# A change to a kernel

A Trainium2 kernel in Tile. Each change is traced through the code before it is run; then its result is given, and at the end why.

## The inputs

From the reference program:

~~~python
D_MODEL = 1024
BATCH = 1
SEQ = 128
DEPTH = 1
DEC_BATCH = 1
DEC_SEQ = 128
PAST_LEN = 128
GRID_W = 64
D_INNER = 2 * D_MODEL
HEAD_DIM = 64
N_HEADS = D_INNER // HEAD_DIM
N_GROUPS = 8
HEADS_PER_GROUP = N_HEADS // N_GROUPS
D_STATE = 128
SSM_CONV = 5
CHUNK = 128
D_XBC = D_INNER + 2 * N_GROUPS * D_STATE
D_CONF = D_MODEL
CONF_KERNEL = 31
N_EXPERTS = 32
TOP_K = 4
D_EXPERT = D_MODEL
SWIGLU_LIMIT = 7.0
SWIGLU_ALPHA = 1.702
D_IN_PROJ = D_INNER + D_XBC + 2 * N_HEADS + 2 * D_CONF + 2 * D_MODEL
EPS = 1e-6
kernel_name = "hybrid_ssd_conformer_moe_diffusion_step"
~~~

The reference program's inputs, by name, type and shape:

~~~text
x_prompt: float32 [1, 128, 1024]
x_sample: float32 [1, 128, 1024]
state_ssm: float32 [1, 1, 2, 32, 64, 128]
c: float32 [1, 1024]
c_ctx: float32 [1024]
w_ada: float32 [1, 1024, 6144]
b_ada: float32 [1, 6144]
norm_mix: float32 [1, 1024]
norm_ffn: float32 [1, 1024]
w_in: float32 [1, 1024, 10304]
ssm_conv_w: float32 [1, 5, 4096]
ssm_conv_b: float32 [1, 4096]
dt_bias: float32 [1, 2, 32]
a_log: float32 [1, 2, 32]
d_skip: float32 [1, 32]
ssm_norm_w: float32 [1, 2048]
w_ssd_out: float32 [1, 2048, 1024]
conf_dw_w: float32 [1, 31, 1024]
conf_dw_b: float32 [1, 1024]
conf_ln_w: float32 [1, 1024]
conf_ln_b: float32 [1, 1024]
w_conf_out: float32 [1, 1024, 1024]
b_conf_out: float32 [1, 1024]
b_gate: float32 [1, 2048]
w_o: float32 [1, 1024, 1024]
w_router: float32 [1, 1024, 32]
b_router: float32 [1, 32]
w_gu: float32 [1, 32, 1024, 2048]
b_gu: float32 [1, 32, 2048]
w_down: float32 [1, 32, 1024, 1024]
b_down: float32 [1, 32, 1024]
norm_final: float32 [1024]
~~~

## The kernel

This version passes the check below. Parts that the changes do not touch are left out, as marked.

~~~python
from contextlib import ExitStack
import numpy as np
import concourse.bass as bass
import concourse.tile as tile
from concourse import mybir
from concourse._compat import with_exitstack
F32 = mybir.dt.float32
F32R = mybir.dt.float32r
BF16 = mybir.dt.bfloat16
I32 = mybir.dt.int32
U32 = mybir.dt.uint32
AF = mybir.ActivationFunctionType
ALU = mybir.AluOpType
PSUM = bass.MemoryType.PSUM
P = 128
D = 1024
KC = D // P
T = 256
NG = 8
NE = 32
# ... lines 21 to 31 stand in the diff
_n = 0
for _name, _w in _SEGS:
# ... lines 34 to 40 stand in the diff
def hybrid_step(ctx, tc, A):
    nc = tc.nc
    V, S, G, PE = nc.vector, nc.scalar, nc.gpsimd, nc.tensor
    con = ctx.enter_context(tc.tile_pool(name="con", bufs=1))
    wk = ctx.enter_context(tc.tile_pool(name="wk", bufs=1))
    keep = ctx.enter_context(tc.tile_pool(name="keep", bufs=1))
    mixer = ctx.enter_context(ExitStack())
    mc = mixer.enter_context(tc.tile_pool(name="mc", bufs=1))
    big = mixer.enter_context(tc.tile_pool(name="big", bufs=1))
    stg = mixer.enter_context(tc.tile_pool(name="stg", bufs=1))
    late_p = mixer.enter_context(tc.tile_pool(name="late", bufs=1))
    phase = mixer.enter_context(ExitStack())
    s1 = phase.enter_context(tc.tile_pool(name="s1", bufs=1))
    ps = ctx.enter_context(tc.tile_pool(name="ps", bufs=1, space=PSUM))
    def bank(tag, name, bufs):
        return ps.tile([P, 512], F32, name=name, tag=tag, bufs=bufs)
    def piece(tag, name, src, shape, pool=None):
        t = (pool or big).tile(shape, F32, name=name, tag=tag)
# ... lines 59 to 77 stand in the diff
    nring = [0]
    def ring():
        t = f"r{nring[0] % 2}"
# ... lines 81 to 87 stand in the diff
    V.tensor_scalar(ident, jp, 0.0, None, op0=ALU.is_equal)
    m_ge = mc.tile([P, P], F32, name="m_ge")
    V.tensor_scalar(m_ge, jp, 0.0, None, op0=ALU.is_ge)
    m_le = mc.tile([P, P], F32, name="m_le")
    V.tensor_scalar(m_le, jp, 0.0, None, op0=ALU.is_le)
    r_gt = mc.tile([P, P], F32R, name="r_gt")
    V.tensor_scalar(r_gt, jp, 0.0, None, op0=ALU.is_gt)
    r_lt = mc.tile([P, P], F32R, name="r_lt")
    V.tensor_scalar(r_lt, jp, 0.0, None, op0=ALU.is_lt)
    iof = con.tile([P, CAP], F32, name="iof")
    G.iota(iof, pattern=[[1, CAP]], base=0, channel_multiplier=0, allow_small_or_imprecise_dtypes=True)
    ones = con.tile([P, P], F32, name="ones")
    V.memset(ones, 1.0)
    b_gt = con.tile([P, P], BF16, name="b_gt")
    V.tensor_scalar(b_gt, jp, 0.0, None, op0=ALU.is_gt)
    b_one = con.tile([P, P], BF16, name="b_one")
    V.memset(b_one, 1.0)
# ... lines 105 to 110 stand in the diff
    V.tensor_add(selp, ident[:, 0:2], ident[:, 32:34])
    V.tensor_add(selp, selp, ident[:, 64:66])
    V.tensor_add(selp, selp, ident[:, 96:98])
    def rstd_of(sums, scale, eps, name, n=2):
        v = wk.tile([P, n], F32, name=name + "v", tag="rv", bufs=2)
        V.tensor_scalar(v, sums, scale, eps, op0=ALU.mult, op1=ALU.add)
        r = wk.tile([P, n], F32, name=name, tag="rr", bufs=2)
        G.tensor_tensor(r, v, mhalf[:, 0:n], ALU.pow)
        return r
    def bcast_rows(out, cols):
        for s in range(2):
            PE.transpose(out[:, s * P:(s + 1) * P], cols[:, s:s + 1].to_broadcast([P, P]), ident)
    def col_sums(out, sq, k, last):
        for s in range(2):
            PE.matmul(out[:, s:s + 1], sq[:, s * P:(s + 1) * P], ones[:, 0:1],
                      start=(k == 0 and s == 0), stop=last, skip_group_check=True)
    th = s1.tile([P, KC, 32], F32, name="th", tag="m41", bufs=2)
    S.activation(th, cT, AF.Tanh, scale=0.5)
    sc_ = mc.tile([P, KC, 32], F32, name="sc_")
    V.scalar_tensor_tensor(sc_, th, 1.0, cT, op0=ALU.add, op1=ALU.mult)
    V.tensor_scalar(sc_, sc_, 0.5, None, op0=ALU.mult)
    mod = con.tile([P, 48, 2], F32, name="mod")
    def do_ada(i, w):
        pm = bank("A", f"pm{i}", 2)
        for r in range(2):
            for j in range(4):
                PE.matmul(pm[32 * j:32 * j + 32, :], sc_[:, 4 * r + j, :], w[:, 4 * r + j, :],
# ... lines 138 to 149 stand in the diff
        S.activation(sq, xn[:, k, :], AF.Square)
        col_sums(st0, sq, k, k == KC - 1)
    r0 = rstd_of(st0[:, 0:2], 1.0 / D, EPS, "r0")
    rb0 = bank("E", "rb0", 1)
    bcast_rows(rb0, r0)
# ... lines 155 to 161 stand in the diff
                           col("norm_mix", 0, 8).unsqueeze(2).to_broadcast([P, 8, 2]),
                           op0=ALU.add, op1=ALU.mult)
    hT = big.tile([P, 2, KC, T], F32R, name="hT", tag="hT")
# ... lines 165 to 176 stand in the diff
    nsplit = [0]
    def ahead(n):
        while len(staged) < n:
            w = next(blocks, None)
            if w is None:
                return
            m = w.shape[2]
            hi = stg.tile([P, KC, P], F32R, name=f"wh{nsplit[0]}", tag="whi", bufs=BUFS)
            lo = stg.tile([P, KC, P], F32R, name=f"wl{nsplit[0]}", tag="wlo", bufs=BUFS)
            S.copy(hi[:, :, 0:m], w)
            (G if nsplit[0] % SPLIT_G == 1 else V).tensor_tensor(lo[:, :, 0:m], w, hi[:, :, 0:m], ALU.subtract)
            nsplit[0] += 1
            staged.append((hi, lo, m))
    def proj(out, hi_m, lo_m, first=True, last=True):
        ahead(1)
        hi, lo, n = staged.pop(0)
# ... lines 193 to 198 stand in the diff
    def proj_h(out):
        proj(out, hT[:, 0], hT[:, 1])
    w_in = A["w_in_pack"]
    w_cf = A["w_conf_out"].rearrange("l (k p) n -> p (l k) n", p=P)
    w_so = A["w_ssd_out"].rearrange("l (k p) n -> p (l k) n", p=P)
    w_o = A["w_o"].rearrange("l (k p) n -> p (l k) n", p=P)
    def weight_blocks():
        def load_in(i):
            return piece(ring(), f"win{i}", w_in[i], [P, KC, 512])
        yield w_dt
        for c in range(4):
            w = load_in(c)
            for i in range(2):
                yield w[:, :, i * P:(i + 1) * P]
                yield w[:, :, 256 + i * P:256 + (i + 1) * P]
        for q in range(4):
            for i in range(2):
                wx = load_in(4 + 3 * q + 2 * i)
                for c in range(4):
                    yield wx[:, :, c * P:(c + 1) * P]
                if i == 0:
                    wz = load_in(5 + 3 * q)
                    for c in range(4):
                        yield wz[:, :, c * P:(c + 1) * P]
        for c in range(4):
            w = load_in(16 + c)
            for i in range(4):
                yield w[:, :, i * P:(i + 1) * P]
        for c in range(4):
            w = piece(ring(), f"wso{c}", w_so[:, :, c * 256:(c + 1) * 256], [P, 16, 256])
# ... lines 229 to 234 stand in the diff
                yield w[:, :, i * P:(i + 1) * P]
        for c in range(2):
            w = piece(ring(), f"wo{c}", w_o[:, :, c * 512:(c + 1) * 512], [P, KC, 512])
            for i in range(4):
                yield w[:, :, i * P:(i + 1) * P]
# ... lines 240 to 247 stand in the diff
    proj_h(pdt[0:64, 0:T])
    nega = mc.tile([64, 1], F32, name="nega")
    S.activation(nega, hcol[:, 1:2], AF.Exp)
    V.tensor_scalar(nega, nega, -1.0, None, op0=ALU.mult)
    x_ = s1.tile([64, T], F32, name="dtx", tag="cacc", bufs=2)
    S.activation(x_, pdt[0:64, 0:T], AF.Identity, bias=hcol[:, 0:1])
    u_ = s1.tile([64, T], F32, name="dtu", tag="cacc", bufs=2)
    V.scalar_tensor_tensor(u_, x_, -1.0, x_, op0=ALU.mult, op1=ALU.min)
    S.activation(u_, u_, AF.Exp)
    z_ = s1.tile([64, T], F32, name="dtz", tag="ctan", bufs=2)
    V.tensor_scalar(z_, u_, 2.0, None, op0=ALU.add)
    V.reciprocal(z_, z_)
    V.tensor_tensor(z_, z_, u_, ALU.mult)
    z2 = s1.tile([64, T], F32, name="dtz2", tag="ctan", bufs=2)
    V.tensor_tensor(z2, z_, z_, ALU.mult)
    p_ = s1.tile([64, T], F32, name="dtp", tag="xw", bufs=2)
    V.tensor_scalar(p_, z2, 1.0 / 19.0, None, op0=ALU.mult)
    for i in (17, 15, 13, 11, 9, 7, 5, 3):
        V.scalar_tensor_tensor(p_, p_, 1.0 / i, z2, op0=ALU.add, op1=ALU.mult)
    V.scalar_tensor_tensor(p_, p_, 1.0, z_, op0=ALU.add, op1=ALU.mult)
    V.tensor_scalar(x_, x_, 0.0, None, op0=ALU.max)
    dtc = s1.tile([64, 2, T], F32, name="dtc", tag="yo", bufs=1)
    V.scalar_tensor_tensor(dtc[:, 0, :], p_, 2.0, x_, op0=ALU.mult, op1=ALU.add)
    V.tensor_scalar(dtc[:, 1, :], dtc[:, 0, :], nega, None, op0=ALU.mult)
    pdT = bank("E", "pdT", 1)
    pv = pdT[:, 0:256].rearrange("p (q s h) -> p q s h", q=2, s=2)
    for q in range(2):
        for s in range(2):
            PE.transpose(pv[:, q, s, :], dtc[:, q, s * P:(s + 1) * P], ident[0:64, 0:64])
    dtT = mc.tile([P, 2, 2, 64], F32, name="dtT")
    V.tensor_copy(dtT, pv)
    adt = mc.tile([P, 2, 2, 64], F32R, name="adt")
    S.copy(adt[:, 0], dtT[:, 1])
    V.tensor_tensor(adt[:, 1], dtT[:, 1], adt[:, 0], ALU.subtract)
    pcum = bank("E", "pcum", 1)
    PE.matmul(pcum[:, 0:32], m_ge, dtT[:, 1, 1, 0:32], start=True, stop=True)
# ... lines 284 to 306 stand in the diff
        yield
        proj_h(pg[:, T:2 * T])
        t = wk.tile([P, T], F32, name=f"gt{j}", tag="mj", bufs=2)
        S.activation(t, pg[:, T:2 * T], AF.Tanh, scale=0.5)
        up = ups[:, j, :]
        V.scalar_tensor_tensor(up[:, SEG0:SEG0 + P], t[:, 0:P], 1.0, pg[:, 0:P], op0=ALU.add, op1=ALU.mult)
# ... lines 313 to 321 stand in the diff
        proj_h(pz[:, 0:T])
        yield
        proj_h(pz[:, T:2 * T])
        t = s1.tile([P, 512], F32, name=f"zt{j}", tag="ctan", bufs=2)
        S.activation(t, pz, AF.Tanh, scale=0.5)
        z = s1.tile([P, 2, T], F32, name=f"zs{j}", tag="zs", bufs=2)
        V.scalar_tensor_tensor(z.rearrange("p a b -> p (a b)"), t, 1.0, pz, op0=ALU.add, op1=ALU.mult)
        zs[j] = z
        yield
    def conv_tile(acc, i, src, t):
        src = src.rearrange("p (s l) -> p s l", s=2)
        S.activation(acc[:, i], src, AF.Identity, scale=cw[:, 64 + t:65 + t], bias=cw[:, 160 + t:161 + t])
        for k in (0, 1, 3, 4):
            o = k - 2
            a, b = max(0, -o), P - max(0, o)
            V.scalar_tensor_tensor(acc[:, i, :, a:b], src[:, :, a + o:b + o], cw[:, k * 32 + t:k * 32 + t + 1],
                                   acc[:, i, :, a:b], op0=ALU.mult, op1=ALU.add)
    def silu2(acc, name):
        th_ = s1.tile([P, 2, 2, P], F32, name=name + "t", tag="ctan", bufs=2)
        S.activation(th_, acc, AF.Tanh)
        o_ = s1.tile([P, 2, 2, P], F32, name=name, tag=name[:2], bufs=2)
        V.scalar_tensor_tensor(o_, th_, 1.0, acc, op0=ALU.add, op1=ALU.mult)
        return o_
    def xbc(g):
        out = []
        for name, tiles in (("xs", (2 * g, 2 * g + 1)), ("bc", (16 + g, 24 + g))):
            pp = bank("A", f"p{name}{g}", 2)
            acc = s1.tile([P, 2, 2, P], F32, name=f"{name}{g}a", tag="cacc", bufs=2)
            for i, t in enumerate(tiles):
                proj_h(pp[:, i * T:(i + 1) * T])
                conv_tile(acc, i, pp[:, i * T:(i + 1) * T], t)
                if i == 1:
                    out.append(silu2(acc, f"{name}{g}"))
                yield
        ssd_in[g] = out
    def ssd_group(g):
        xs, bc = ssd_in[g]
        h0 = s1.tile([P, 2, 256], F32, name=f"h0_{g}", tag="h0", bufs=2)
        S.dma_start(h0, A["state_pack"][g])
        ptx = bank("C", f"ptx{g}", 2)
        for s in range(2):
            for i in range(2):
                PE.transpose(ptx[:, s * 256 + i * P:s * 256 + (i + 1) * P], xs[:, i, s, :], ident)
        xdt = s1.tile([P, 2, 2, 4, 64], F32, name=f"xdt{g}", tag="xdt", bufs=1)
        pxv = ptx.rearrange("p (s h c) -> p s h c", s=2, h=4)
        c0 = 4 * g
        V.tensor_tensor(xdt[:, 0], pxv, dtT[:, 0, :, c0:c0 + 4].unsqueeze(3).to_broadcast([P, 2, 4, 64]), ALU.mult)
        for s in range(2):
            for h in range(4):
                c0 = 32 + 4 * g + h
                S.activation(xdt[:, 1, s, h, :], pxv[:, s, h, :], AF.Copy, scale=dtT[:, 0, s, c0:c0 + 1])
        yield
        pG = bank("C", f"pG{g}", 2)
        for s in range(2):
            PE.matmul(pG[:, s * P:(s + 1) * P], bc[:, 0, s, :], bc[:, 1, s, :], start=True, stop=True)
        PE.transpose(pG[:, 256:256 + P], bc[:, 0, 0, :], ident)
        gm = s1.tile([P, 2, 2, P], F32, name=f"gm{g}", tag="gm", bufs=1)
        for d, m in ((0, m_ge), (1, m_le)):
            V.tensor_tensor(gm[:, d], pG[:, 0:256].rearrange("p (s l) -> p s l", s=2),
                            m[:, None, :].to_broadcast([P, 2, P]), ALU.mult)
        bt = s1.tile([P, P], F32, name=f"bt{g}", tag="bt", bufs=1)
        S.copy(bt, pG[:, 256:256 + P])
        py = bank("D", f"py{g}", 1)
        pyv = py.rearrange("p (t s l) -> p t s l", t=2, s=2)
        xw = s1.tile([P, 2, 4, 64], F32, name=f"xw{g}", tag="xw", bufs=2)
# ... lines 387 to 407 stand in the diff
                    for hh in range(2):
                        h = 2 * t + hh
                        PE.matmul(pyv[64 * hh:64 * hh + 64, t, s, :], xdt[:, d, s, h, :], pm[:, h, :],
                                  start=not started, stop=False, skip_group_check=True)
                        started = True if hh else started
# ... lines 413 to 419 stand in the diff
        pyv2 = pyo.rearrange("p (d h c) -> p d h c", d=2, h=4)
        for d in range(2):
            for h in range(4):
                S.activation(yo[:, d, h, :], pyv2[:, d, h, :], AF.Copy, scale=dec[:, d, 4 * g + h:4 * g + h + 1])
        for t in range(2):
            for d in range(2):
                PE.matmul(pyv[:, t, 1, :], yo[:, d, 2 * t:2 * t + 2, :], ident, start=False, stop=(d == 1),
                          skip_group_check=True)
        yield
        pst = bank("C", f"pst{g}", 2)
# ... lines 430 to 433 left out
        sto = s1.tile([P, 512], F32, name=f"sto{g}", tag="sto", bufs=1)
        S.copy(sto, pst)
        S.dma_start(A["o_state"][g], sto)
        yield
        y2 = s1.tile([P, 2, T], F32, name=f"y2_{g}", tag="y2", bufs=1)
        for t in range(2):
            V.scalar_tensor_tensor(y2[:, t, :], xs[:, t].rearrange("p s l -> p (s l)"), col("d_skip", 2 * g + t),
                                   py[:, t * T:(t + 1) * T], op0=ALU.mult, op1=ALU.add)
        V.tensor_tensor(y2, y2, zs[2 * g], ALU.mult)
        sq = s1.tile([P, 2, T], F32, name=f"ysq{g}", tag="ctan", bufs=2)
        S.activation(sq, y2, AF.Square)
        st = bank("E", f"yst{g}", 1)
        for t in range(2):
            col_sums(st, sq[:, t, :], t, t == 1)
        yield
        r = rstd_of(st[:, 0:2], 1.0 / 256, 4 * EPS, f"yr{g}")
        rb = bank("E", f"yrb{g}", 1)
        bcast_rows(rb, r)
# ... lines 452 to 458 stand in the diff
                next(q[0])
# ... lines 460 to 477 stand in the diff
            run(zgate(2 * g + 2))
        run(ada_unit(4 + g))
    gt = late_p.tile([P, 16, T], F32, name="gates", tag="gs")
    def gates(j):
        pg = bank("A", f"pgt{j}", 2)
        for i in range(2):
            o = pg[:, i * T:(i + 1) * T]
# ... lines 485 to 490 stand in the diff
    phase.close()
    s2 = phase.enter_context(tc.tile_pool(name="s2", bufs=1))
    chl = s2.tile([P, 2, KC, T], F32R, name="chl", tag="chl")
    yhi = s2.tile([P, 16, T], F32R, name="yhi", tag="yhi")
    ylo = s2.tile([P, 16, T], F32R, name="ylo", tag="ylo")
    for h in range(4):
# ... lines 497 to 502 stand in the diff
        for q in range(4):
            sl = slice(q * 512, (q + 1) * 512)
            f = s2.tile([NE, 512], F32, name=f"bf{q}", tag="bf", bufs=1)
            S.dma_start(f, A["b_gu"][0, :, sl])
            t = s2.tile([NE, 512], BF16, name=f"bt{q}", tag="bt", bufs=1)
            S.copy(b3[0:NE, sl], f)
            G.tensor_tensor(f, f, b3[0:NE, sl], ALU.subtract)
            yield
            S.copy(t, f)
            G.tensor_tensor(f, f, t, ALU.subtract)
# ... lines 513 to 560 stand in the diff
        for i in range(2):
            o = po[:, i * T:(i + 1) * T]
            for hf in range(2):
                proj(o, yhi[:, 8 * hf:8 * hf + 8], ylo[:, 8 * hf:8 * hf + 8], first=hf == 0, last=hf == 1)
                if hf == 0:
                    yield
            V.scalar_tensor_tensor(om[:, j + i, :], gt[:, j + i, :], 1.0, o, op0=ALU.add, op1=ALU.mult)
# ... lines 568 to 577 stand in the diff
    for j in range(KC):
        if j % 2 == 0:
            po = bank("A", f"pcf{j}", 2)
        o = po[:, (j % 2) * T:(j % 2 + 1) * T]
        proj(o, chl[:, 0], chl[:, 1])
        mj = wk.tile([P, T], F32, name=f"m{j}", tag="mj", bufs=2)
        S.activation(mj, o, AF.Identity, bias=col("b_conf", j))
        V.scalar_tensor_tensor(mj, gt[:, 8 + j, :], 1.0, mj, op0=ALU.add, op1=ALU.mult)
        V.tensor_tensor(mj, mj, om[:, j, :], ALU.add)
        S.copy(mhl[:, 0, j, :], mj)
        V.tensor_tensor(mhl[:, 1, j, :], mj, mhl[:, 0, j, :], ALU.subtract)
    g1h = con.tile([P, KC, 2], F32, name="g1h")
    V.tensor_scalar(g1h, mod[:, 16:24, :], 0.5, None, op0=ALU.mult)
    a2 = con.tile([P, KC, 2], F32, name="a2")
    V.scalar_tensor_tensor(a2, mod[:, 32:40, :], 1.0,
                           col("norm_ffn", 0, 8).unsqueeze(2).to_broadcast([P, 8, 2]),
                           op0=ALU.add, op1=ALU.mult)
    xT = keep.tile([P, KC, T], F32, name="xT", tag="cu")
    S.dma_start(xT, A["x_pack"])
    lgb = con.tile([P, 2, NE], F32, name="lgb")
    plb = bank("E", "plb", 1)
    for s in range(2):
        o = plb[:, s * NE:(s + 1) * NE]
        for k in range(KC):
            PE.matmul(o, mod[:, 24 + k, s:s + 1].to_broadcast([P, P]), w_r[:, k, :], start=(k == 0), stop=False)
        PE.matmul(o, ones[0:1, :], b_r, start=False, stop=True)
    V.tensor_copy(lgb, plb[:, 0:2 * NE].rearrange("p (s e) -> p s e", s=2))
    h2T = keep.tile([P, KC, T], F32, name="h2T", tag="xn", bufs=1)
    raw = late_p.tile([P, 2, 2, D], F32, name="raw", tag="gs")
    for i in range(4):
        pt = bank("C", f"psh{i}", 2)
        for k in range(4):
            PE.transpose(pt[:, k * P:(k + 1) * P],
                         mod[:, 24 + 4 * (i % 2) + k, i // 2:i // 2 + 1].to_broadcast([P, P]), ident)
        S.copy(raw[:, 1, i // 2, (i % 2) * 512:(i % 2 + 1) * 512], pt)
    st2 = bank("E", "st2", 1)
    plg = bank("D", "plg", 1)
    for j in range(KC):
        if j % 2 == 0:
            po = bank("A", f"pwo{j}", 2)
        o = po[:, (j % 2) * T:(j % 2 + 1) * T]
        proj(o, mhl[:, 0], mhl[:, 1])
        for s in range(2):
            sl = slice(s * P, (s + 1) * P)
            V.scalar_tensor_tensor(xT[:, j, sl], o[:, sl], g1h[:, j, s:s + 1], xT[:, j, sl], op0=ALU.mult, op1=ALU.add)
            S.activation(h2T[:, j, sl], xT[:, j, sl], AF.Copy, scale=a2[:, j, s:s + 1])
        sq = wk.tile([P, T], F32, name=f"xsq{j}", tag="mj", bufs=2)
# ... lines 625 to 642 left out
    for s in range(2):
        for q in range(2):
            sl = slice(q * 512, (q + 1) * 512)
            V.scalar_tensor_tensor(h2[:, s, sl], raw[:, 0, s, sl], r2[:, s:s + 1], raw[:, 1, s, sl], op0=ALU.mult, op1=ALU.add)
    mixer.close()
    sm = ctx.enter_context(tc.tile_pool(name="sm", bufs=1))
# ... lines 649 to 674 left out
    def combine():
        for s in range(2):
# ... lines 677 to 679 left out
            pr = sm.tile([P, TOPK], F32, name=f"pr{s}")
# ... lines 681 to 689 left out
        V.tensor_scalar(half, comb, 0.5, None, op0=ALU.mult)
# ... lines 691 to 756 left out
        S.activation(tg, gm, AF.Tanh, scale=0.851)
        um = sm.tile([P, 512], F32, name=name + "um", tag="um", bufs=1)[:, 0:wd]
        V.tensor_scalar(um, banks[1][:, 0:wd], 7.0, -7.0, op0=ALU.min, op1=ALU.max)
        V.scalar_tensor_tensor(gm, tg, 1.0, gm, op0=ALU.add, op1=ALU.mult)
        V.scalar_tensor_tensor(gm, um, 1.0, gm, op0=ALU.add, op1=ALU.mult)
# ... lines 762 to 789 left out
        py = bank("D", name + "py", 1)
# ... lines 791 to 798 left out
    def add_out(sT, y, s, q, wd, name):
        pc = bank("C", f"{name}pc{s}{q}", 2)
        PE.matmul(pc[:, 0:wd], sT, y, start=True, stop=True)
        sl = slice(q * wd, (q + 1) * wd)
# ... lines 803 to 865 left out
    down(NE - 1)
    add_pair(sT[NE - 2], ys[NE - 2], f"e{NE - 2}")
    ss = sm.tile([P, 2], F32, name="fss")
    nf = sm.tile([P, D], F32, name="nf", tag="xg", bufs=2)
    for i in range(2):
        pt = bank("C", f"pnf{i}", 2)
        for k in range(4):
            PE.transpose(pt[:, k * P:(k + 1) * P], col("norm_final", 4 * i + k).to_broadcast([P, P]), ident)
        S.copy(nf[:, i * 512:(i + 1) * 512], pt)
    for s in range(2):
        for q in range(2):
            sl = slice(q * 512, (q + 1) * 512)
            pg2 = bank("A", f"pg2_{s}{q}", 2)
            px1 = bank("B", f"px1_{s}{q}", 2)
            for k in range(4):
                b = 4 * q + k
                PE.transpose(pg2[:, k * P:(k + 1) * P], mod[:, 40 + b, s:s + 1].to_broadcast([P, P]), ident)
                PE.transpose(px1[:, k * P:(k + 1) * P], xT[:, b, s * P:(s + 1) * P], ident)
            V.tensor_tensor(acc[:, s, sl], acc[:, s, sl], pg2, ALU.mult)
            V.tensor_tensor(acc[:, s, sl], acc[:, s, sl], px1, ALU.add)
        x2 = sm.tile([P, D], F32, name=f"x2_{s}", tag="xg", bufs=2)
        S.activation(x2, acc[:, s], AF.Square, accum_out=ss[:, s:s + 1])
        rf = rstd_of(ss[:, s:s + 1], 1.0 / D, EPS, f"rf{s}", 1)
        V.scalar_tensor_tensor(acc[:, s], acc[:, s], rf, nf, op0=ALU.mult, op1=ALU.mult)
        nc.sync.dma_start(A["o_prompt" if s == 0 else "o_sample"], acc[:, s])
def layout(inputs):
    a = {k: np.asarray(v) for k, v in inputs.items()}
    def cols(v):
        return np.ascontiguousarray(v.reshape(-1, P).T)
# ... lines 895 to 897 left out
    for c in range(4):
        order += [(go + 256 * c, 256), (go + D + 256 * c, 256)]
    for q in range(4):
        for part in (2 * q, None, 2 * q + 1):
            if part is None:
                order.append((512 * q, 512))
            else:
                order += [(xo + 256 * part, 256), (bo + P * part, P), (co + P * part, P)]
    order.append((ao, 2048))
# ... lines 907 to 913 stand in the diff
    c_pack = np.zeros((P, KC, 32), np.float32)
    c_pack[:, :, 0] = cols(a["c_ctx"])
    c_pack[:, :, 1] = cols(a["c"])
    x = np.concatenate([a["x_prompt"][0], a["x_sample"][0]])
# ... lines 918 to 924 stand in the diff
        "w_in_pack": w_in_pack, "state_pack": state_pack,
    }
    for k in ("w_ada", "w_ssd_out", "w_conf_out", "w_o", "w_router", "b_router", "w_gu", "b_gu", "w_down", "b_down"):
        ins[k] = a[k]
    return {k: np.ascontiguousarray(v) for k, v in ins.items()}
_OUTS = {"o_prompt": (P, D), "o_sample": (P, D), "o_state": (NG, P, 512)}
def build(nc, ins):
    A = {k: nc.dram_tensor(f"in_{k}", v.shape, mybir.dt.from_np(v.dtype), kind="ExternalInput").ap()
# ... lines 933 to 939 stand in the diff
    from concourse.bass_utils import run_bass_kernel_spmd as _run
    ins = layout(inputs)
    nc = _bacc.Bacc("TRN2", target_bir_lowering=False, num_devices=1)
    build(nc, ins)
    r = _run(nc, [{f"in_{k}": v for k, v in ins.items()}], core_ids=[0])
    got = r.results[0]
    st = got["o_state"].reshape(NG, 2, 64, 2, 2, P)
    st = st.transpose(3, 0, 4, 1, 2, 5).reshape(1, 1, 2, 32, 64, P)
    return (got["o_prompt"][None], got["o_sample"][None], np.ascontiguousarray(st))
~~~

## The check

Each version is built for the chip and then run in the instruction-level simulator with its race detector on. The run must end, and the outputs must be finite and agree with the reference within bounds. A version can fail by a data race, a semaphore race, a deadlock, NaN or inf, wrong values, a read of memory that it has not written, or a refusal by the build. The simulator fills memory that was never written with NaN and refuses most reads of bytes that still belong to an earlier tile. Tile gives a tile its slot at its first write; tiles of one tag take their slots in the order in which the code first writes them, while other ready work may be reordered; a deadlock over slots is found when the kernel is built. The race detector takes semaphore waits and drains, with what follows from them, as order. Queue order serves between TensorE's matmuls and transposes, except in the row-tile case below; on another engine it does not order a compute instruction's write after an earlier compute instruction's read, whatever the distance. It also counts as data races, when nothing orders them, two engines on one PSUM bank and 32-partition quadrant, reads included; two matmuls from different row tiles of one tiling mode into one bank and quadrant; and two Pool instructions in which different Q7 cores both read or both write the same 16 partitions, the cores being counted from each operand's start partition. A wait on an engine's compute instruction covers its earlier compute instructions. Most reads of SBUF or PSUM bytes last written under another tensor's name are refused, padding included.

## Change 1, to the kernel above

~~~diff
--- before.py
+++ after.py
@@ -21,11 +21,10 @@
 TOPK = 4
 CAP = 64
 OVER = 32
-CONV_G = (0, 3)
-SPLIT_G = 6
-CONV_END = 0
+SPLIT_G = 1000
+CONV_LAG = 4
 EPS = 1e-6
-_SEGS = [("conv_w", 160), ("conv_b", 32), ("dw_w", 248), ("dw_b", 8), ("ln_w", 8), ("ln_b", 8),
+_SEGS = [("conv_w", 160), ("conv_b", 32), ("dw_b", 8), ("ln_w", 8), ("ln_b", 8),
          ("b_conf", 8), ("b_gate", 16), ("ssm_nw", 16), ("norm_mix", 8), ("norm_ffn", 8),
          ("b_ada", 48), ("d_skip", 16), ("norm_final", 8)]
 COL = {}
@@ -34,7 +33,8 @@
     COL[_name] = _n
     _n += _w
 NPRM = _n
-PADW = 301
+PADW = 320
+IMW = 314
 SEG0, SEG1, SEGSTEP = 15, 158, 79
 NOUT = 286
 @with_exitstack
@@ -59,19 +59,16 @@
         nc.sync.dma_start(t, src)
         return t
     cT = s1.tile([P, KC, 32], F32, name="cT", tag="m40", bufs=2)
-    S.dma_start(cT, A["c_pack"])
+    nc.sync.dma_start(cT, A["c_pack"])
     xn = keep.tile([P, KC, T], F32, name="xn", tag="xn", bufs=1)
     S.dma_start(xn, A["x_pack"])
     prm = con.tile([P, NPRM], F32, name="prm")
     S.dma_start(prm, A["prm"])
     hcol = mc.tile([64, 2], F32, name="hcol")
-    S.dma_start(hcol, A["head_cols"])
     w_dt = s1.tile([P, KC, 64], F32, name="w_dt", tag="sto", bufs=1)
-    S.dma_start(w_dt, A["w_dt"])
+    w_cd = mc.tile([P, 256], F32, name="w_cd")
     w_r = con.tile([P, KC, NE], F32, name="w_r")
-    S.dma_start(w_r, A["w_router"].rearrange("l (k p) e -> p (l k) e", p=P))
     b_r = con.tile([1, NE], F32, name="b_r")
-    S.dma_start(b_r, A["b_router"])
     def col(name, j, n=1):
         return prm[:, COL[name] + j:COL[name] + j + n]
     ada_w = A["w_ada"].rearrange("l (k p) n -> p (l k) n", p=P)
@@ -81,7 +78,12 @@
         nring[0] += 1
         return t
     def load_ada(i):
-        return piece(ring(), f"ada{i}", ada_w[:, :, i * 512:(i + 1) * 512], [P, KC, 512])
+        pool, tag = (late_p, "gs" if i == 2 else "y") if i in (2, 3) else (big, ring())
+        t = pool.tile([P, KC, 512], F32, name=f"ada{i}", tag=tag)
+        for h in range(2 if i < 4 else 1):
+            k = slice(4 * h, 4 * h + 4) if i < 4 else slice(0, KC)
+            nc.sync.dma_start(t[:, k], ada_w[:, k, i * 512:(i + 1) * 512])
+        return t
     jp = s1.tile([P, P], I32, name="jp", tag="bt", bufs=1)
     G.iota(jp, pattern=[[1, P]], base=0, channel_multiplier=-1)
     ident = con.tile([P, P], F32, name="ident")
@@ -105,6 +107,9 @@
     sel3 = con.tile([96, NE], BF16, name="sel3")
     for i in range(3):
         V.tensor_copy(sel3[32 * i:32 * i + 32, :], ident[32 * i:32 * i + 32, 32 * i:32 * i + 32])
+    m_cv = mc.tile([P, NE], F32, name="m_cv")
+    for i in range(4):
+        V.tensor_scalar(m_cv[32 * i:32 * i + 32, :], ident[32 * i:32 * i + 32, 32 * i:32 * i + 32], 0.5, None, op0=ALU.mult)
     mhalf = con.tile([P, 2], F32, name="mhalf")
     V.memset(mhalf, -0.5)
     selp = mc.tile([P, 2], F32, name="selp")
@@ -138,12 +143,17 @@
                           start=(r == 0), stop=(r == 1), skip_group_check=True)
         sb = wk.tile([P, 512], F32, name=f"modr{i}", tag="modr", bufs=1)
         S.copy(sb, pm)
-        pc = bank("E", f"pc{i}", 1)
+        pc = bank("D" if i < 4 else "E", f"pc{i}", 1)
         for b in range(4):
             PE.matmul(pc[:, 2 * b:2 * b + 2], sb[:, b * P:(b + 1) * P], selp, start=True, stop=True)
         V.tensor_tensor(mod[:, 4 * i:4 * i + 4, :], pc[:, 0:8].rearrange("p (b s) -> p b s", s=2),
                         col("b_ada", 4 * i, 4).unsqueeze(2).to_broadcast([P, 4, 2]), ALU.add)
     ada = {i: load_ada(i) for i in range(4)}
+    nc.sync.dma_start(w_dt, A["w_dt"])
+    nc.sync.dma_start(hcol, A["head_cols"])
+    nc.sync.dma_start(w_cd, A["conv_pack"])
+    for i in range(2):
+        do_ada(i, ada[i])
     st0 = bank("E", "st0", 1)
     for k in range(KC):
         sq = wk.tile([P, T], F32, name=f"sqx{k}", tag="mj", bufs=2)
@@ -155,7 +165,7 @@
     for h in range(2):
         V.tensor_tensor(xn[:, 4 * h:4 * h + 4, :], xn[:, 4 * h:4 * h + 4, :],
                         rb0[:, None, 0:T].to_broadcast([P, 4, T]), ALU.mult)
-    for i in range(4):
+    for i in range(2, 4):
         do_ada(i, ada[i])
     a1 = con.tile([P, KC, 2], F32, name="a1")
     V.scalar_tensor_tensor(a1, mod[:, 8:16, :], 1.0,
@@ -165,12 +175,8 @@
     for k in range(KC):
         for s in range(2):
             sl = slice(s * P, (s + 1) * P)
-            if k % 2:
-                S.activation(xn[:, k, sl], xn[:, k, sl], AF.Identity, scale=a1[:, k, s:s + 1], bias=mod[:, k, s:s + 1])
-            else:
-                V.tensor_scalar(xn[:, k, sl], xn[:, k, sl], a1[:, k, s:s + 1], mod[:, k, s:s + 1],
-                                op0=ALU.mult, op1=ALU.add)
-        S.copy(hT[:, 0, k, :], xn[:, k, :])
+            S.activation(hT[:, 0, k, sl], xn[:, k, sl], AF.Identity, scale=a1[:, k, s:s + 1], bias=mod[:, k, s:s + 1])
+            V.tensor_scalar(xn[:, k, sl], xn[:, k, sl], a1[:, k, s:s + 1], mod[:, k, s:s + 1], op0=ALU.mult, op1=ALU.add)
         V.tensor_tensor(hT[:, 1, k, :], xn[:, k, :], hT[:, 0, k, :], ALU.subtract)
     AHEAD, BUFS = 3, 4
     staged = []
@@ -193,6 +199,7 @@
         ahead(AHEAD)
         for k in range(KC):
             PE.matmul(out, hi[:, k, 0:n], hi_m[:, k, :], start=first and k == 0, stop=False, skip_group_check=True)
+        for k in range(KC):
             PE.matmul(out, hi[:, k, 0:n], lo_m[:, k, :], start=False, stop=False, skip_group_check=True)
         for k in range(KC):
             PE.matmul(out, lo[:, k, 0:n], hi_m[:, k, :], start=False, stop=last and k == KC - 1, skip_group_check=True)
@@ -229,6 +236,8 @@
             for i in range(2):
                 for hf in range(2):
                     yield w[:, 8 * hf:8 * hf + 8, i * P:(i + 1) * P]
+        nc.sync.dma_start(w_r, A["w_router"].rearrange("l (k p) e -> p (l k) e", p=P))
+        nc.sync.dma_start(b_r, A["b_router"])
         for c in range(2):
             w = piece(ring(), f"wcf{c}", w_cf[:, :, c * 512:(c + 1) * 512], [P, KC, 512])
             for i in range(4):
@@ -240,8 +249,6 @@
     blocks = weight_blocks()
     cw = mc.tile([P, 192], F32, name="cw")
     V.tensor_scalar(cw, col("conv_w", 0, 192), 0.5, None, op0=ALU.mult)
-    dw = mc.tile([P, 248], F32, name="dw")
-    V.tensor_scalar(dw, col("dw_w", 0, 248), 0.5, None, op0=ALU.mult)
     bg = mc.tile([P, 16], F32, name="bg")
     V.tensor_scalar(bg, col("b_gate", 0, 16), 0.5, None, op0=ALU.mult)
     pdt = bank("A", "pdt", 2)
@@ -284,23 +291,45 @@
     PE.matmul(pcum[:, 32:64], m_le, dtT[:, 1, 1, 32:64], start=True, stop=True)
     dec = mc.tile([P, 2, 32], F32, name="dec")
     S.activation(dec, pcum[:, 0:64].rearrange("p (d h) -> p d h", d=2), AF.Exp)
-    cu = keep.tile([P, KC, PADW], F32, name="cu", tag="cu")
-    ups = keep.tile([P, KC, PADW + 15], F32, name="ups", tag="xn", bufs=1)
+    cu = keep.tile([P, KC, NOUT], F32, name="cu", tag="cu")
+    ups = keep.tile([P, KC, PADW], F32, name="ups", tag="xn", bufs=1)
     G.memset(ups, 0.0)
-    def conv_taps(j, up):
-        c = cu[:, j, 0:NOUT]
-        V.tensor_scalar(c, up[:, 0:NOUT], dw[:, j:j + 1], col("dw_b", j), op0=ALU.mult, op1=ALU.add)
-        for k in range(1, 31):
-            if k % 2 == 0:
+    def conv_load(c):
+        buf = late_p.tile([P, 2 * 4 * IMW + 1024], F32, name=f"im{c}", tag=("gs", "y")[c % 2])
+        im = buf[:, 0:8 * IMW].rearrange("p (i b w) -> p i b w", i=2, b=4)
+        for b in range(4):
+            for h in range(4):
+                S.dma_start(im[32 * h:32 * h + 32, :, b, :], ups[32 * b:32 * b + 32, 2 * c:2 * c + 2, h:h + IMW])
+        return im, buf[:, 8 * IMW:]
+    def conv_tile31(t, im, wst):
+        wst = wst.rearrange("p (b j c) -> p b j c", b=4, j=8)
+        V.tensor_tensor(wst.rearrange("p b j c -> p (b j) c"),
+                        w_cd[:, 32 * t:32 * t + 32].unsqueeze(2).to_broadcast([P, 32, 32]),
+                        m_cv[:, None, :].to_broadcast([P, 32, 32]), ALU.mult)
+        yield
+        pc = bank("C", f"pcv{t}", 2)
+        for j in range(8):
+            for b in range(4):
+                PE.matmul(pc[32 * b:32 * b + 32, 0:NOUT], wst[:, b, j, :], im[:, t % 2, b, 4 * j:4 * j + NOUT],
+                          start=(j == 0), stop=(j == 7), skip_group_check=True)
+            if j == 3:
                 yield
-            if j not in CONV_G:
-                V.scalar_tensor_tensor(c, up[:, k:k + NOUT], dw[:, k * 8 + j:k * 8 + j + 1], c,
-                                       op0=ALU.mult, op1=ALU.add)
-            else:
-                pr = wk.tile([P, NOUT], F32, name=f"pr{j}_{k}", tag="pr", bufs=2)
-                S.activation(pr, up[:, k:k + NOUT], AF.Copy, scale=dw[:, k * 8 + j:k * 8 + j + 1])
-                G.tensor_tensor(c, c, pr, ALU.add)
-        yield
+        S.activation(cu[:, t, :], pc[:, 0:NOUT], AF.Identity, bias=col("dw_b", t))
+    def conv():
+        for c in range(4):
+            while c not in loaded:
+                yield
+            for _ in range(CONV_LAG if c == 0 else 0):
+                yield
+            im, w1 = loaded[c]
+            w0 = s1.tile([P, 1024], F32, name=f"wst{c}", tag="xdt", bufs=1)
+            gens = [conv_tile31(2 * c, im, w0), conv_tile31(2 * c + 1, im, w1)]
+            for g in gens:
+                next(g)
+            for g in gens:
+                for _ in g:
+                    yield
+                yield
     def glu(j):
         pg = bank("A", f"pglu{j}", 2)
         proj_h(pg[:, 0:T])
@@ -313,9 +342,12 @@
         V.scalar_tensor_tensor(up[:, SEG1:SEG1 + 2 * SEGSTEP].rearrange("p (r c) -> p r c", r=2)[:, :, 0:64],
                                t[:, P:T].rearrange("p (r c) -> p r c", r=2), 1.0,
                                pg[:, P:T].rearrange("p (r c) -> p r c", r=2), op0=ALU.add, op1=ALU.mult)
-        taps_q[j in CONV_G].append(conv_taps(j, up))
-        yield
-    yT = late_p.tile([P, 16, T], F32, name="yT", tag="y")
+        yield
+    yT = xc = None
+    def alloc_late():
+        nonlocal yT, xc
+        yT = late_p.tile([P, 16, T], F32, name="yT", tag="y")
+        xc = keep.tile([P, KC, T], F32, name="xc", tag="xn", bufs=1)
     zs = {}
     def zgate(j):
         pz = bank("A", f"pz{j}", 2)
@@ -387,21 +419,20 @@
         started = False
         yield
         for s in range(2):
+            pss = bank("B", f"pss{g}{s}", 2)
             for d in range(2):
                 c0 = d * 32 + 4 * g
                 mv = m_ge if d == 0 else m_le
-                mvs = []
                 for q in range(2):
                     m4 = s1.tile([P, 4, P], F32R, name=f"m4_{g}{s}{d}{q}", tag=f"m4{q}", bufs=2)
                     G.tensor_tensor(m4, mv[:, None, :].to_broadcast([P, 4, P]),
                                     adt[:, q, s, c0:c0 + 4].unsqueeze(2).to_broadcast([P, 4, P]), ALU.mult)
-                    mvs.append(m4)
-                pss = bank("B", f"pss{g}{s}{d}", 2)
-                for q in range(2):
-                    PE.matmul(pss, r_lt if d == 0 else r_gt, mvs[q].rearrange("p h l -> p (h l)"),
-                              start=(q == 0), stop=(q == 1))
-                L = s1.tile([P, 4, P], F32, name=f"L{g}{s}{d}", tag="L", bufs=2)
-                S.activation(L, pss.rearrange("p (h l) -> p h l", h=4), AF.Exp)
+                    PE.matmul(pss, r_lt if d == 0 else r_gt, m4.rearrange("p h l -> p (h l)"),
+                              start=(d == 0 and q == 0), stop=(d == 1 and q == 1))
+            yield
+            L = s1.tile([P, 4, P], F32, name=f"L{g}{s}", tag="L", bufs=2)
+            S.activation(L, pss.rearrange("p (h l) -> p h l", h=4), AF.Exp)
+            for d in range(2):
                 pm = s1.tile([P, 4, P], F32, name=f"P{g}{s}{d}", tag="Pm", bufs=2)
                 V.tensor_tensor(pm, L, gm[:, d, s, None, :].to_broadcast([P, 4, P]), ALU.mult)
                 for t in range(2):
@@ -413,7 +444,7 @@
                 if s == 0:
                     e = P - 1 if d == 0 else 0
                     G.tensor_tensor(xw[:, d], xdt[:, d, 0], L[:, :, e:e + 1].to_broadcast([P, 4, 64]), ALU.mult)
-                yield
+            yield
         pyo = bank("C", f"pyo{g}", 2)
         PE.matmul(pyo, bc[:, 1, 1, :], h0.rearrange("p d c -> p (d c)"), start=True, stop=True)
         yo = s1.tile([P, 2, 4, 64], F32, name=f"yo{g}", tag="yo", bufs=1)
@@ -452,7 +483,46 @@
         for t in range(2):
             V.scalar_tensor_tensor(yT[:, 2 * g + t, :], y2[:, t, :], col("ssm_nw", 2 * g + t), rb[:, 0:T],
                                    op0=ALU.mult, op1=ALU.mult)
-    taps_q, ssd_q, ssd_in = [[], []], [], {}
+    def layer_norm():
+        stm = bank("E", "stm", 1)
+        for k in range(KC):
+            a = SEG1 - SEG0
+            PE.matmul(stm[:, 0:1], cu[:, k, 0:P], ones[:, 0:1], start=(k == 0), stop=(k == KC - 1), skip_group_check=True)
+            for r in range(2):
+                PE.matmul(stm[64 * r:64 * r + 64, 1:2], cu[:, k, a + r * SEGSTEP:a + r * SEGSTEP + 64], ones[:, 0:1],
+                          start=False, stop=(k == KC - 1), skip_group_check=True)
+        nm = wk.tile([P, 2], F32, name="nm", tag="rv", bufs=2)
+        V.tensor_scalar(nm, stm[:, 0:2], -1.0 / D, None, op0=ALU.mult)
+        mb = bank("E", "mb", 1)
+        bcast_rows(mb, nm)
+        V.tensor_tensor(xc[:, :, 0:P], cu[:, :, 0:P], mb[:, None, 0:P].to_broadcast([P, KC, P]), ALU.add)
+        for r in range(2):
+            a = SEG1 - SEG0 + r * SEGSTEP
+            V.tensor_tensor(xc[:, :, P + 64 * r:P + 64 * r + 64], cu[:, :, a:a + 64],
+                            mb[:, None, P + 64 * r:P + 64 * r + 64].to_broadcast([P, KC, 64]), ALU.add)
+        yield
+        xq = keep.tile([P, KC, T], F32, name="xq", tag="cu")
+        stv = bank("E", "stv", 1)
+        for k in range(KC):
+            if k % 2 == 0:
+                S.activation(xq[:, k:k + 2], xc[:, k:k + 2], AF.Square)
+            col_sums(stv, xq[:, k, :], k, k == KC - 1)
+        yield
+        rl = rstd_of(stv[:, 0:2], 1.0 / D, EPS, "rl")
+        rbl = bank("E", "rbl", 1)
+        bcast_rows(rbl, rl)
+        lnh = con.tile([P, 16], F32, name="lnh")
+        V.tensor_scalar(lnh, col("ln_w", 0, 16), 0.5, None, op0=ALU.mult)
+        xt2 = keep.tile([P, KC, T], F32, name="xt2", tag="cu")
+        for k in range(0, KC, 2):
+            two = xc[:, k:k + 2]
+            V.tensor_tensor(two, two, rbl[:, None, 0:T].to_broadcast([P, 2, T]), ALU.mult)
+            for i in (k, k + 1):
+                S.activation(xc[:, i, :], xc[:, i, :], AF.Identity, scale=lnh[:, i:i + 1], bias=lnh[:, 8 + i:9 + i])
+            S.activation(xt2[:, k:k + 2], two, AF.Tanh)
+            V.scalar_tensor_tensor(two, xt2[:, k:k + 2], 1.0, two, op0=ALU.add, op1=ALU.mult)
+            yield
+    conv_q, ssd_q, ssd_in, loaded = [conv()], [], {}, {}
     def step(q, n):
         while n and q:
             try:
@@ -460,18 +530,26 @@
                 n -= 1
             except StopIteration:
                 q.pop(0)
-    def run(unit, taps=1, steps=2):
+    def run(unit, steps=2):
         for _ in unit:
             step(ssd_q, steps)
-            for q in taps_q:
-                step(q, taps)
     def ada_unit(i):
         do_ada(i, load_ada(i))
         yield
     for j in range(KC):
-        run(glu(j))
+        for n, _ in enumerate(glu(j)):
+            step(conv_q, 1)
+            if n == 0 and j % 2 == 0 and j:
+                loaded[j // 2 - 1] = conv_load(j // 2 - 1)
     for g in range(NG):
-        run(xbc(g))
+        for n, _ in enumerate(xbc(g)):
+            step(conv_q, 1)
+            step(ssd_q, 2)
+            if g == n == 0:
+                loaded[3] = conv_load(3)
+        if g == 0:
+            step(conv_q, 1000)
+            alloc_late()
         ssd_q.append(ssd_group(g))
         if g % 2 == 0:
             run(zgate(2 * g))
@@ -485,6 +563,7 @@
             proj_h(o)
             S.activation(gt[:, j + i, :], o, AF.Tanh, scale=0.5, bias=bg[:, j + i:j + i + 1])
             yield
+    ssd_q.append(layer_norm())
     for j in range(0, 16, 2):
         run(gates(j))
     step(ssd_q, 1000)
@@ -497,6 +576,11 @@
         sl = slice(4 * h, 4 * h + 4)
         S.copy(yhi[:, sl], yT[:, sl])
         V.tensor_tensor(ylo[:, sl], yT[:, sl], yhi[:, sl], ALU.subtract)
+    def split_conf():
+        for k in range(0, KC, 2):
+            S.copy(chl[:, 0, k:k + 2], xc[:, k:k + 2])
+            V.tensor_tensor(chl[:, 1, k:k + 2], xc[:, k:k + 2], chl[:, 0, k:k + 2], ALU.subtract)
+            yield
     bp = ctx.enter_context(tc.tile_pool(name="bp", bufs=1, side="right"))
     b3 = bp.tile([96, 2 * D], BF16, name="b3")
     def split_bias():
@@ -513,48 +597,6 @@
             S.copy(b3[NE:2 * NE, sl], t)
             S.copy(b3[2 * NE:3 * NE, sl], f)
             yield
-    def layer_norm():
-        stm = bank("E", "stm", 1)
-        for k in range(KC):
-            a = SEG1 - SEG0
-            PE.matmul(stm[:, 0:1], cu[:, k, 0:P], ones[:, 0:1], start=(k == 0), stop=(k == KC - 1), skip_group_check=True)
-            for r in range(2):
-                PE.matmul(stm[64 * r:64 * r + 64, 1:2], cu[:, k, a + r * SEGSTEP:a + r * SEGSTEP + 64], ones[:, 0:1],
-                          start=False, stop=(k == KC - 1), skip_group_check=True)
-        nm = wk.tile([P, 2], F32, name="nm", tag="rv", bufs=2)
-        V.tensor_scalar(nm, stm[:, 0:2], -1.0 / D, None, op0=ALU.mult)
-        mb = bank("E", "mb", 1)
-        bcast_rows(mb, nm)
-        xc = keep.tile([P, KC, T], F32, name="xc", tag="xn", bufs=1)
-        V.tensor_tensor(xc[:, :, 0:P], cu[:, :, 0:P], mb[:, None, 0:P].to_broadcast([P, KC, P]), ALU.add)
-        for r in range(2):
-            a = SEG1 - SEG0 + r * SEGSTEP
-            V.tensor_tensor(xc[:, :, P + 64 * r:P + 64 * r + 64], cu[:, :, a:a + 64],
-                            mb[:, None, P + 64 * r:P + 64 * r + 64].to_broadcast([P, KC, 64]), ALU.add)
-        yield
-        xq = keep.tile([P, KC, T], F32, name="xq", tag="cu")
-        stv = bank("E", "stv", 1)
-        for k in range(KC):
-            if k % 2 == 0:
-                S.activation(xq[:, k:k + 2], xc[:, k:k + 2], AF.Square)
-            col_sums(stv, xq[:, k, :], k, k == KC - 1)
-        yield
-        rl = rstd_of(stv[:, 0:2], 1.0 / D, EPS, "rl")
-        rbl = bank("E", "rbl", 1)
-        bcast_rows(rbl, rl)
-        lnh = con.tile([P, 16], F32, name="lnh")
-        V.tensor_scalar(lnh, col("ln_w", 0, 16), 0.5, None, op0=ALU.mult)
-        xt2 = keep.tile([P, KC, T], F32, name="xt2", tag="cu")
-        for k in range(0, KC, 2):
-            two = xc[:, k:k + 2]
-            V.tensor_tensor(two, two, rbl[:, None, 0:T].to_broadcast([P, 2, T]), ALU.mult)
-            for i in (k, k + 1):
-                S.activation(xc[:, i, :], xc[:, i, :], AF.Identity, scale=lnh[:, i:i + 1], bias=lnh[:, 8 + i:9 + i])
-            S.activation(xt2[:, k:k + 2], two, AF.Tanh)
-            V.scalar_tensor_tensor(two, xt2[:, k:k + 2], 1.0, two, op0=ALU.add, op1=ALU.mult)
-            S.copy(chl[:, 0, k:k + 2], two)
-            V.tensor_tensor(chl[:, 1, k:k + 2], two, chl[:, 0, k:k + 2], ALU.subtract)
-            yield
     om = late_p.tile([P, KC, T], F32, name="om", tag="y")
     def ssd_out(j):
         po = bank("A", f"pso{j}", 2)
@@ -568,10 +610,8 @@
             yield
     for j in range(0, 8, 2):
         run(ssd_out(j))
-        if j == CONV_END:
-            for q in taps_q:
-                step(q, 1000)
-            ssd_q.append(layer_norm())
+        if j == 0:
+            ssd_q.append(split_conf())
             ssd_q.append(split_bias())
     step(ssd_q, 1000)
     mhl = big.tile([P, 2, KC, T], F32R, name="mhl", tag="hT")
@@ -907,7 +947,7 @@
     idx = np.concatenate([np.arange(o, o + n) for o, n in order])
     w_in_pack = w_in[:, idx].reshape(KC, P, -1, 512).transpose(2, 1, 0, 3)
     prm = np.concatenate([
-        cols(a["ssm_conv_w"]), cols(a["ssm_conv_b"]), cols(a["conf_dw_w"]), cols(a["conf_dw_b"]),
+        cols(a["ssm_conv_w"]), cols(a["ssm_conv_b"]), cols(a["conf_dw_b"]),
         cols(a["conf_ln_w"]), cols(a["conf_ln_b"]), cols(a["b_conf_out"]), cols(a["b_gate"]),
         cols(a["ssm_norm_w"]), cols(a["norm_mix"]), cols(a["norm_ffn"]), cols(a["b_ada"]),
         cols(np.repeat(a["d_skip"].reshape(-1), 64)), cols(a["norm_final"])], axis=1)
@@ -918,7 +958,11 @@
     x_pack = x.reshape(T, KC, P).transpose(2, 1, 0)
     st = a["state_ssm"][0, 0].reshape(2, NG, 256, P)
     state_pack = st.transpose(1, 3, 0, 2)
+    taps = np.zeros((32, D), np.float32)
+    taps[:31] = a["conf_dw_w"].reshape(31, D)
+    conv_pack = taps.reshape(8, 4, KC, 4, 32).transpose(1, 4, 2, 3, 0).reshape(P, 256)
     ins = {
+        "conv_pack": conv_pack,
         "c_pack": c_pack, "x_pack": x_pack, "prm": prm,
         "head_cols": np.stack([a["dt_bias"].reshape(-1), a["a_log"].reshape(-1)], axis=1),
         "w_dt": w_in[:, 6144:6208].reshape(KC, P, 64).transpose(1, 0, 2),
@@ -933,7 +977,7 @@
          for k, v in ins.items()}
     for k, shape in _OUTS.items():
         A[k] = nc.dram_tensor(k, shape, F32, kind="ExternalOutput").ap()
-    with tile.TileContext(nc) as tc:
+    with tile.TileContext(nc, schedule_with_timeline_sim=True) as tc:
         hybrid_step(tc, A)
 def kernel(**inputs):
     import concourse.bacc as _bacc
~~~

### Trace

1. The hunks in order.
 - Constants: `PADW` 320, `IMW` 314, `CONV_LAG` 4, `SPLIT_G` 1000; `dw_w` leaves `_SEGS`.
 - Loads: `w_dt`, `hcol`, `w_r`, `b_r` move; `w_cd` is new. `load_ada` puts i=2, 3 in late tags "gs" and "y".
 - `m_cv` is new; `pc` for i<4 goes to bank D; `do_ada(0..1)` runs earlier.
 - `hT` hi comes straight from ScalarE; `proj` runs all hi·hi before hi·lo.
 - The tap loops become `conv_load`, `conv_tile31` and `conv`, on late "gs"/"y", s1 "xdt" and bank C.
 - `alloc_late` makes `yT` and `xc`. One `pss` and one `L` now serve both directions.
 - `layer_norm` moves before the gates; `split_conf` is new. The host builds `conv_pack`. The scheduler option is set.

2. Columns of `prm`. The host drops `conf_dw_w` from the same place where `_SEGS` drops `dw_w`. `cw` still reads 160+32 contiguous columns, and `lnh` still reads `ln_w` and `ln_b` contiguously. The offsets agree.

3. Moved loads: does every read follow its write? `w_dt`, `hcol` and `w_cd` are loaded before `proj_h(pdt...)`. `w_r` and `b_r` are loaded when the generator passes the last `wso` block, which happens before the first `wcf` block can be yielded. Their printed first reads, in the `plb` loop, come after every `proj(o, chl...)`. All are written in time, under their own names.

4. Early `do_ada`. It needs `sc_`, `selp` and `b_ada`, all written above. Bank D holds pc0..pc3 in turn with bufs=1, and `py0` comes much later. Four `start=True` matmuls on disjoint columns do not accumulate, so clearing the bits harms nothing. "gs" and "y" hold 16 KiB per partition (`gates` and `yT`, 16·256·4), and an ada tile is 8·512·4, the same. The two half DMAs cover k 0..3 and 4..7.

5. `hT`. ScalarE reads `xn[:, k, sl]`, then VectorE overwrites it in place. Is the write after the read ordered? Both are accesses to a tracked tile, so the dependency tracker inserts the wait. The lo part is VectorE's value minus the rounded hi, so a last-bit difference between the engines lands in lo.

6. Im2col bounds. `im[32h+q, i, b, w] = ups[32b+q, 2c+i, h+w]`. The largest source index is 3+313=316, below 320. Matmul j reads 4j..4j+285, at most 313, below 314. `ups` is memset whole, so the tail is zero and not NaN; the rearranged slice ends at 158+158=316. The sixteen DMAs (4 b × 4 h) fill every partition and block of `im`. Source and destination are both [32, 2, 314], with the partition in dim 0.

7. Weights. `reshape(8,4,KC,4,32).transpose(1,4,2,3,0)` gives (h, q, t, b, j): row 32h+q, column 32t+8b+j. `wst[p,b,j,c]` is that times `m_cv[p,c]`, which is 0.5 where p%32=c. The output at partition 32b+c, column n is the sum over h, j of 0.5·w[4j+h]·ups[32b+c, n+4j+h]. That is the old tap sum with k=4j+h; tap 31 is zero. The bias `dw_b` is unscaled, as before.

8. PSUM in the convolution. Outputs sit at partitions 32b, K is 128 and M is 32: column tiles in one row tile, so queue order serves. Could `start=(j==0)` for one b clear another's bits? The Trainium skill's PSUM page says the clear covers only the bank's written quadrants, and each b is one quadrant. 286 fp32 fit one bank. ScalarE's read covers written columns only and waits for the matmuls.

9. Slot order of the im buffers, with two steps per `glu`. The five steps through j=2 n=0 only wait, and `loaded[0]` is set after the fifth. j=2 n=1 through j=4 n=0 are the four lags, after which `loaded[1]` is set. j=4 n=1 builds both weights and does half of tile 0; j=5 n=0 ends tile 0; j=5 n=1 does half of tile 1; j=6 n=0 ends tile 1. Only then is `conv_load(2)` called on "gs". j=6 n=1 starts c=1, and g=0 n=0 ends tile 3 just before `conv_load(3)` on "y". So does any reader of an old buffer, `w1` included, come after its successor's first write? None does; the margin is zero but sufficient.

10. The drain. `step(conv_q, 1000)` finishes c=2 and c=3 before `alloc_late` and before `ssd_group(0)` is queued. Tag "xdt" (4096 bytes either way) goes wst0..wst3, then `xdt0`; bank C goes pcv, then ptx. `yT` follows im3, and `gates` follows im2. `xc` follows `ups`, whose last DMA reads are already traced.

11. Merged `pss`. With jp = column − partition, direction 0 gives sum over m<k≤l and direction 1 gives sum over l≤k<m. Does adding them corrupt either? For l>m the second is empty, for l<m the first is, and on the diagonal both are zero. `gm[:, d]` keeps the matching half, and `e` = 127 or 0 reads the right edge for `xw`. The chain opens once (d=0, q=0), closes at d=1, q=1, and fills 512 columns of one bank. Yields per group stay at four here, so step pacing is unchanged.

12. `layer_norm` earlier. It queues behind `ssd_group(7)`, reads `cu`, fully written over 286 columns (largest index 143+79+64=286), and runs on bank E in turn. `xq` takes "cu" after the `xc` adds. `step(ssd_q, 1000)` ends it before `phase.close()`. `split_conf` drains before `proj(o, chl...)`, and `h2T` takes "xn" later.

13. Space. Added: 1024 for `w_cd`, 128 for `m_cv`, 128 for `ups`. Removed: 992 for `dw`, 992 of `prm`, 480 of `cu`, 2304 of `pr`. The total falls.

14. The removed GpSimd taps leave no reader of `pr` or `dw`. What the scheduler option does is not printed, and the Trainium skill does not say; tracked dependencies still have to hold under another order.

15. Weighing. No printed line gives a certain fault. The riskiest access is the reuse of "gs" and "y" by im2 and im3; it is closed by the step count that ends tiles 1 and 3 just before those loads. What remains is an unseen effect of the scheduling option on slots. The forecast is that this version passes.

Verdict before the run: it passes the check (chance of passing: 82 in 100).

### Result

The version passed the check.

## Why change 1 passed

A near version deadlocked:

~~~text
DeadlockException: Deadlock detected!
Tile im3_1818 (needed by I-1885, InstDMACopy from kernel.py::303) is waiting for a slot of tag 'y' of pool 'late' (bufs=1); all of that tag's slots are held by yT_386.
Tile h0_4_2823 (needed by I-2824, InstDMACopy from kernel.py::378) is waiting for a slot of tag 'h0' of pool 's1' (bufs=2); all of that tag's slots are held by h0_2_2046, h0_3_2521.
Tile L40_2898 (needed by I-2899, InstActivation from kernel.py::420) is waiting for a slot of tag 'L' of pool 's1' (bufs=2); all of that tag's slots are held by L30_2597, L31_2665.
[cut]
~~~

From that version to this one (the hunks that bear on the fault; 8 others are left out):

~~~diff
--- before.py
+++ after.py
@@ -23,5 +23,5 @@
 OVER = 32
 SPLIT_G = 1000
-CONV_LAG = 2
+CONV_LAG = 4
 EPS = 1e-6
 _SEGS = [("conv_w", 160), ("conv_b", 32), ("dw_b", 8), ("ln_w", 8), ("ln_b", 8),
@@ -294,29 +295,40 @@
     ups = keep.tile([P, KC, PADW], F32, name="ups", tag="xn", bufs=1)
     G.memset(ups, 0.0)
-    def conv_pair(c):
+    def conv_load(c):
         buf = late_p.tile([P, 2 * 4 * IMW + 1024], F32, name=f"im{c}", tag=("gs", "y")[c % 2])
         im = buf[:, 0:8 * IMW].rearrange("p (i b w) -> p i b w", i=2, b=4)
-        wst = buf[:, 8 * IMW:].rearrange("p (b j c) -> p b j c", b=4, j=8)
-        yield
         for b in range(4):
             for h in range(4):
                 S.dma_start(im[32 * h:32 * h + 32, :, b, :], ups[32 * b:32 * b + 32, 2 * c:2 * c + 2, h:h + IMW])
-        for _ in range(CONV_LAG):
-            yield
-        for i in range(2):
-            t = 2 * c + i
-            V.tensor_tensor(wst.rearrange("p b j c -> p (b j) c"),
-                            w_cd[:, 32 * t:32 * t + 32].unsqueeze(2).to_broadcast([P, 32, 32]),
-                            m_cv[:, None, :].to_broadcast([P, 32, 32]), ALU.mult)
-            yield
-            pc = bank("C", f"pcv{t}", 2)
-            for j in range(8):
-                for b in range(4):
-                    PE.matmul(pc[32 * b:32 * b + 32, 0:NOUT], wst[:, b, j, :], im[:, i, b, 4 * j:4 * j + NOUT],
-                              start=(j == 0), stop=(j == 7), skip_group_check=True)
-                if j == 3:
+        return im, buf[:, 8 * IMW:]
+    def conv_tile31(t, im, wst):
+        wst = wst.rearrange("p (b j c) -> p b j c", b=4, j=8)
+        V.tensor_tensor(wst.rearrange("p b j c -> p (b j) c"),
+                        w_cd[:, 32 * t:32 * t + 32].unsqueeze(2).to_broadcast([P, 32, 32]),
+                        m_cv[:, None, :].to_broadcast([P, 32, 32]), ALU.mult)
+        yield
+        pc = bank("C", f"pcv{t}", 2)
+        for j in range(8):
+            for b in range(4):
+                PE.matmul(pc[32 * b:32 * b + 32, 0:NOUT], wst[:, b, j, :], im[:, t % 2, b, 4 * j:4 * j + NOUT],
+                          start=(j == 0), stop=(j == 7), skip_group_check=True)
+            if j == 3:
+                yield
+        S.activation(cu[:, t, :], pc[:, 0:NOUT], AF.Identity, bias=col("dw_b", t))
+    def conv():
+        for c in range(4):
+            while c not in loaded:
+                yield
+            for _ in range(CONV_LAG if c == 0 else 0):
+                yield
+            im, w1 = loaded[c]
+            w0 = s1.tile([P, 1024], F32, name=f"wst{c}", tag="xdt", bufs=1)
+            gens = [conv_tile31(2 * c, im, w0), conv_tile31(2 * c + 1, im, w1)]
+            for g in gens:
+                next(g)
+            for g in gens:
+                for _ in g:
                     yield
-            S.activation(cu[:, t, :], pc[:, 0:NOUT], AF.Identity, bias=col("dw_b", t))
-            yield
+                yield
     def glu(j):
         pg = bank("A", f"pglu{j}", 2)
@@ -331,8 +343,10 @@
                                t[:, P:T].rearrange("p (r c) -> p r c", r=2), 1.0,
                                pg[:, P:T].rearrange("p (r c) -> p r c", r=2), op0=ALU.add, op1=ALU.mult)
-        if j % 2:
-            conv_q.append(conv_pair(j // 2))
-        yield
-    yT = late_p.tile([P, 16, T], F32, name="yT", tag="y")
+        yield
+    yT = xc = None
+    def alloc_late():
+        nonlocal yT, xc
+        yT = late_p.tile([P, 16, T], F32, name="yT", tag="y")
+        xc = keep.tile([P, KC, T], F32, name="xc", tag="xn", bufs=1)
     zs = {}
     def zgate(j):
@@ -509,6 +523,5 @@
             V.scalar_tensor_tensor(two, xt2[:, k:k + 2], 1.0, two, op0=ALU.add, op1=ALU.mult)
             yield
-    xc = keep.tile([P, KC, T], F32, name="xc", tag="xn", bufs=1)
-    conv_q, ssd_q, ssd_in = [], [], {}
+    conv_q, ssd_q, ssd_in, loaded = [conv()], [], {}, {}
     def step(q, n):
         while n and q:
@@ -521,12 +534,21 @@
         for _ in unit:
             step(ssd_q, steps)
-            step(conv_q, 1)
     def ada_unit(i):
         do_ada(i, load_ada(i))
         yield
     for j in range(KC):
-        run(glu(j))
+        for n, _ in enumerate(glu(j)):
+            step(conv_q, 1)
+            if n == 0 and j % 2 == 0 and j:
+                loaded[j // 2 - 1] = conv_load(j // 2 - 1)
     for g in range(NG):
-        run(xbc(g))
+        for n, _ in enumerate(xbc(g)):
+            step(conv_q, 1)
+            step(ssd_q, 2)
+            if g == n == 0:
+                loaded[3] = conv_load(3)
+        if g == 0:
+            step(conv_q, 1000)
+            alloc_late()
         ssd_q.append(ssd_group(g))
         if g % 2 == 0:
@@ -545,5 +567,4 @@
     for j in range(0, 16, 2):
         run(gates(j))
-    step(conv_q, 1000)
     step(ssd_q, 1000)
     phase.close()
~~~

The easiest place to break is tag "y" of pool `late` (bufs=1), shared by `ada3`, `im1`, `im3`, `yT` and, after the splits, `om`. Tiles of a tag take the slot in the order of their first writes. `yT` is first written by `ssd_group(0)` and read only by the later `yhi`/`ylo` splits, so `im3` must be written and read before it.

The near version broke this order. `conv_q.append(conv_pair(j // 2))` gave generators of nine yields each, stepped once per `run` yield. Counted from the first step after `glu(1)`, `im3`'s DMAs come at step 29, in `run(xbc(2))`. `ssd_group(0)` has nine yields, so at two steps per yield it writes `yT` at step 22, in the first `ada_unit`. The message matches: `im3` waits for 'y', held by `yT`. The waits on `h0` and `L` are likely consequences.

Here `loaded[3] = conv_load(3)` runs at `xbc(0)`'s first yield. Then `step(conv_q, 1000)` and `alloc_late()` precede `ssd_q.append(ssd_group(g))`, so no `yT` write can come earlier in code. `CONV_LAG = 4` ends tiles 1 and 3 just before `conv_load(2)` and `conv_load(3)`. The slot rule comes from the checker's stated behaviour and the message.

On a chip. No chip run of this version is shown, and a pass in the simulator leaves that open.

The trace in hindsight. Steps 9 and 10 decided it: the hand-run steps put the first write of `im3`, and the drain, before `ssd_group(0)` is queued. Recounting gives the same steps, 13 for tile 1 and 17 for tile 3. The space figures of step 13 also agree.

One slip: step 12's "largest index 143+79+64=286" is the exclusive end; the last column read is 285.

Step 14 left `schedule_with_timeline_sim=True` open as unprinted. The pass settles that doubt for this build only.

To carry over. When tiles of different phases share a bufs=1 tag and generators interleave them, count the steps to each first write and last read. On a bufs=1 tag, a long-lived tile such as `yT` must be first written, in code, only after every tile of its tag that is needed before its own last read has been first written; draining those tiles first, as here, is the safe way.
